# A change to a kernel

A Trainium2 kernel in Tile. Each change is traced through the code before it is run; then its result is given, and at the end why.

## The inputs

From the reference program:

~~~python
D_MODEL = 1024
BATCH = 1
SEQ = 2048
DEPTH = 1
DEC_BATCH = 1
DEC_SEQ = 256
PAST_LEN = 128
HEAD_DIM = 64
M_HEADS = 8
M_WIDTH = M_HEADS * HEAD_DIM
A_HEADS = 8
A_KV_HEADS = 2
A_WIDTH = A_HEADS * HEAD_DIM
KV_WIDTH = A_KV_HEADS * HEAD_DIM
MIX_WIDTH = M_WIDTH + A_WIDTH
N_GATES = 4 * M_HEADS
IN_COLS = 4 * M_WIDTH + N_GATES + A_WIDTH + 2 * KV_WIDTH
D_FF = 2816
CONV_W = 3
GRID_W = 64
CHUNK = 64
Q_BLOCK = 128
ROPE_THETA = 10000.0
EPS = 1e-6
kernel_name = "hybrid_mlstm_gqa_convffn_encoder"
_drawn_inputs = setup_inputs
def setup_inputs(seed: int = 0) -> dict:
    key = jax.random.key(seed)
    ks = jax.random.split(key, 20)
    nrm = jax.random.normal
    f32 = jnp.float32
    forget_bias = jnp.tile(jnp.linspace(3.0, 6.0, M_HEADS, dtype=f32), 2)
    b_gates = jnp.concatenate([
        0.1 * nrm(ks[0], (DEPTH, 2 * M_HEADS), f32),
        forget_bias[None] + 0.1 * nrm(ks[1], (DEPTH, 2 * M_HEADS), f32),
    ], axis=-1)
    conv_center = jnp.array([0.0, 1.0, 0.0], f32).reshape(1, 3, 1)
    return {
        "x_prompt": nrm(ks[2], (BATCH, SEQ, D_MODEL), f32),
        "x_sample": nrm(ks[3], (DEC_BATCH, DEC_SEQ, D_MODEL), f32),
        "w_in": nrm(ks[4], (DEPTH, D_MODEL, IN_COLS), f32) * D_MODEL ** -0.5,
        "b_gates": b_gates,
        "mh_norm_w": 1.0 + 0.05 * nrm(ks[5], (DEPTH, M_WIDTH), f32),
        "q_norm_w": 1.0 + 0.05 * nrm(ks[6], (DEPTH, HEAD_DIM), f32),
        "k_norm_w": 1.0 + 0.05 * nrm(ks[7], (DEPTH, HEAD_DIM), f32),
        "w_out": nrm(ks[8], (DEPTH, MIX_WIDTH, D_MODEL), f32) * MIX_WIDTH ** -0.5,
        "norm1_w": 1.0 + 0.05 * nrm(ks[9], (DEPTH, D_MODEL), f32),
        "norm2_w": 1.0 + 0.05 * nrm(ks[10], (DEPTH, D_MODEL), f32),
        "w_up": nrm(ks[11], (DEPTH, D_MODEL, 2 * D_FF), f32) * D_MODEL ** -0.5,
        "conv_w": conv_center + 0.3 * nrm(ks[12], (DEPTH, CONV_W, 2 * D_FF), f32),
        "conv_b": 0.01 * nrm(ks[13], (DEPTH, 2 * D_FF), f32),
        "w_down": nrm(ks[14], (DEPTH, D_FF, D_MODEL), f32) * D_FF ** -0.5,
        "final_norm_w": 1.0 + 0.05 * nrm(ks[15], (D_MODEL,), f32),
    }
def setup_inputs(seed=0):
    import zlib
    import numpy as np
    out = dict(_drawn_inputs(seed))
    spreads = {}
    factors = {'q_norm_w': 8.0, 'k_norm_w': 8.0, 'conv_b': 7.639, 'mh_norm_w': 3.215}
    for name, (base, spread) in spreads.items():
        noise = np.random.default_rng([zlib.crc32(name.encode()), seed]).standard_normal(out[name].shape)
        drawn = base * np.exp(spread * noise) if base else spread * noise
        out[name] = __import__('jax').numpy.asarray(drawn.astype(out[name].dtype))
    for name, factor in factors.items():
        out[name] = (out[name] * factor).astype(out[name].dtype)
    return out
~~~

## The kernel

This version passes the check below. Parts that the changes do not touch are left out, as marked.

~~~python
from contextlib import ExitStack, nullcontext
import numpy as np
import concourse.bass as bass
import concourse.tile as tile
from concourse import mybir
from concourse.masks import make_identity
F32 = mybir.dt.float32
F32R = mybir.dt.float32r
AF = mybir.ActivationFunctionType
ALU = mybir.AluOpType
AX = mybir.AxisListType
PSUM = bass.MemoryType.PSUM
DRAM = bass.MemoryType.DRAM
P = 128
D = 1024
NCC = D // P
T1, T2 = 2048, 256
T = T1 + T2
NT = T // P
NT1 = T1 // P
HD = 64
FF = 2816
NFC = FF // P
EPS = 1e-6
NEG = -1e30
ACOL = 2048
MPRI = 2000
STORE = "sync"
# ... lines 29 to 50 stand in the diff
QZB = 2
RWM = 4
S1B = 2
DMB = 6
KWB = 2
LEAD = 1.3
A_PAIR = 2.3
A_MAX = 0.23
A_PREP = 1.0
C_MM = 1.43
C_LEAD = 12.0
# ... lines 62 to 79 stand in the diff
LOP = ()
DLAG = 6
SEGS = ((0, NT1), (NT1, NT))
def f32(ap):
    return ap.bitcast(F32)
class Ctx:
    pass
def rstd_of(g, pool, ms, n, name):
    nc = g.nc
    r = pool.tile([P, n], F32, tag="rstd", name=name)
    nc.gpsimd.tensor_scalar(r, ms, EPS, None, ALU.add)
    g.power = nc.gpsimd.tensor_tensor(r, r, g.mhalf[:, 0:n], ALU.pow).ins
    return r
def split(g, hi, lo, src, r, col=None):
    nc = g.nc
    nc.sync.dma_start(r, src)
    nc.scalar.activation(hi, r, AF.Copy, scale=1.0 if col is None else col)
    if col is None:
        nc.vector.tensor_tensor(lo, r, f32(hi), ALU.subtract)
    else:
        nc.vector.scalar_tensor_tensor(lo, r, col, f32(hi), ALU.mult, ALU.subtract)
def load_split(g, hi, lo, src, pool, name, step, col=None, bufs=2):
    n = src.shape[-1]
    for k in range(0, n, step):
        r = pool.tile([P, step], F32, tag="raw", name=f"{name}_{k}", bufs=bufs)
        split(g, hi[:, k:k + step], lo[:, k:k + step], src[:, k:k + step], r, col)
def rstd_cols(g, sp, pp, sqs, n, ptag, name, bufs=1):
    nc = g.nc
    k = n // P
    ps = pp.tile([P, 512], F32, tag=ptag, name="rs_" + name, bufs=bufs)
    for t in range(k):
        for i, sq in enumerate(sqs):
            nc.tensor.matmul(ps[:, 504 + 2 * t:506 + 2 * t], sq[:, t * P:(t + 1) * P], g.ones, start=i == 0,
                             stop=i == len(sqs) - 1)
    r = sp.tile([P, 4], F32, tag="rcol", name="rcol_" + name)[:, 0:k]
    nc.vector.tensor_scalar(r, ps[:, 504:504 + 2 * k].rearrange("p (t o) -> p t o", o=2)[:, :, 0], EPS, None, ALU.add)
    nc.gpsimd.tensor_tensor(r, r, g.mhalf[:, 0:k], ALU.pow)
    return ps, r
def rstd_rows(g, ps, r, n):
    for t in range(n // P):
        g.nc.tensor.matmul(ps[:, t * P:(t + 1) * P], r[:, t:t + 1].to_broadcast([P, P]), g.ident, start=True, stop=True)
    return ps[:, 0:n]
def rstd_bc(g, sp, pp, sqs, n, ptag, name, bufs=1):
    return rstd_rows(g, *rstd_cols(g, sp, pp, sqs, n, ptag, name, bufs), n)
def phase_a(g, tc, sw, st_x, after_x, after_mm, after_pj, wm):
    nc = g.nc
    with ExitStack() as st:
        sp = st.enter_context(tc.tile_pool(name="a_s", bufs=2, reuse_waits="tile"))
        cp = st.enter_context(tc.tile_pool(name="a_c", bufs=1, reuse_waits="tile"))
        pp = st.enter_context(tc.tile_pool(name="a_p", bufs=2, space=PSUM, reuse_waits="tile"))
        st_f = st.enter_context(ExitStack())
        wp = st_f.enter_context(tc.tile_pool(name="a_w", bufs=1, reuse_waits="tile"))
        sf = st_f.enter_context(tc.tile_pool(name="a_f", bufs=2, reuse_waits="tile"))
        st_j = st.enter_context(ExitStack())
        pj_ = st_j.enter_context(tc.tile_pool(name="a_j", bufs=2, space=PSUM, reuse_waits="tile"))
        sx = st_x.enter_context(tc.tile_pool(name="a_x", bufs=2, side="right", reuse_waits="tile"))
        pp.tile([P, 2, P], F32R, tag="pk", name="place_pk")
# ... lines 137 to 141 left out
        ws = [wp.tile([P, 2, 800], F32R, name=f"w_a{c}") for c in range(NCC)]
        nTs = {}
        order = list(range(NT1, NT)) + list(range(NT1))
        first = [sw.tile([P, D], F32, tag="w", name=f"first{k}", bufs=WB) for k in range(8)]
        xw = [first[k].rearrange("p (c t) -> p c t", c=NCC) for k in range(NX0)]
        xs = {}
        def front_a(i):
            n = order.index(i)
            x = xw[n] if n < NX0 else sx.tile([P, NCC, P], F32, tag="x", name=f"x{i}", bufs=3)
            nc.sync.dma_start(x, g.xT[i])
            xq = sx.tile([P, NCC, P], F32, tag="xq", name=f"xq{i}", bufs=2)
            nc.scalar.activation(xq, x, AF.Square, scale=1.0 / 32.0)
            sq = sf.tile([P, P], F32, tag="sq", name=f"sq{i}")
            if n == 0:
                nc.vector.tensor_reduce(sq, xq.rearrange("p c t -> p t c"), AX.X, ALU.add)
            else:
                for k in (4, 2):
                    nc.gpsimd.tensor_tensor(xq[:, 0:k], xq[:, 0:k], xq[:, k:2 * k], ALU.add)
# ... lines 160 to 188 left out
        def tables2(n):
            eng = nc.gpsimd if n.start else nc.vector
# ... lines 191 to 194 left out
        def mm(*tiles):
            pjs = [pj_.tile([P, 1024], F32, tag="pj", name=f"pj{i}", bufs=2) for i in tiles]
            cols = ((0, 512), (512, 800))
# ... lines 198 to 208 left out
        def post_a(i, pj):
# ... lines 210 to 220 left out
            xq = sp.tile([P, 10, HD], F32, tag="t2", name=f"qkq{i}", bufs=2)
            nc.scalar.activation(xq, qk, AF.Square, scale=0.125)
            ms = sp.tile([P, 10], F32, tag="ms10", name=f"ms10_{i}")
            nc.vector.tensor_reduce(ms, xq, AX.X, ALU.add)
            return qk, rstd_of(g, sp, ms, 10, f"rqk{i}")
        def post_b(i, qk, r):
# ... lines 227 to 229 left out
            t1 = sp.tile([P, 10, HD], F32, tag="t1", name=f"t1_{i}", bufs=1)
            t2 = sp.tile([P, 10, HD], F32, tag="t2", name=f"t2_{i}", bufs=2)
# ... lines 232 to 247 left out
        def gates(i0, n):
            f = g.gtm[:, i0:i0 + n, 1, :]
            t4 = sp.tile([P, 4, 4, 16], F32, tag="t4", name=f"t4_{i0}", bufs=1)
# ... lines 251 to 325 left out
        for _ in steps[0]:
            pass
        post2(order[-1], prev)
def gate_math(g, tc):
# ... lines 330 to 332 left out
    for (c0, c1) in SEGS:
# ... lines 334 to 337 left out
    with ExitStack() as st:
        sp = st.enter_context(tc.tile_pool(name="g_s", bufs=1, side="right", reuse_waits="tile"))
        pp = st.enter_context(tc.tile_pool(name="g_p", bufs=1, space=PSUM, side="right", reuse_waits="tile"))
# ... lines 341 to 349 left out
        end = (select("e_last", [[0, P]], -(P - 1), 1), select("e_first", [[0, P]], 0, -1))
# ... lines 351 to 368 left out
        nm = sp.tile([P, 2, NT, 8], F32, name="nm")
        nc.vector.tensor_tensor(nm, b.rearrange("p n b h -> p b n h"), mt, ALU.subtract)
        pe = []
        for d in range(2):
            pe.append(pp.tile([P, 2, NT, 8], F32, tag="pb" if d else "pt", name=f"pe{d}"))
# ... lines 374 to 378 left out
        for d in range(2):
            nc.vector.tensor_copy(nml[:, d], pe[d][:, 1])
            for (c0, c1) in SEGS:
                dst, src = (slice(c0 + 1, c1), slice(c0, c1 - 1))[::1 - 2 * d]
# ... lines 383 to 389 left out
        nc.scalar.activation(tok(3), mt, AF.Exp, scale=-1.0)
# ... lines 391 to 408 left out
def attention(g, tc, s1, s2, pp):
    nc = g.nc
    sp = s1
# ... lines 412 to 422 left out
    def load_kv(grp, k0, k1, after=None):
# ... lines 424 to 426 left out
        sp = s2 if n == NT1 else s1
# ... lines 428 to 466 left out
        grp, s.qs, k0, k1 = hbs[n]
# ... lines 468 to 473 left out
        s.nm = "%d_%d" % s.qs[0][0:2]
        qz = qzs.pop(n)
        pq = pp.tile([P, 512], F32R, tag="sc", name="pq" + s.nm)
# ... lines 477 to 486 left out
    def maxstep(s):
        t, z0 = s.todo.pop(0)
        w = min(512, s.nk * P - z0 * 512)
        ps = pp.tile([P, 512], F32, tag="sc", name=f"px{s.nm}_{t}_{z0}")
# ... lines 491 to 499 left out
        pr = pp.tile([P, 512], F32, tag="sc", name="pr" + s.nm)
# ... lines 501 to 504 left out
    def scores(s, kp):
        N = s.N
        parts = []
        for z in range(2):
            ps = pp.tile([P, 512], F32, tag="sc", name=f"ps{s.nm}_{kp}_{z}")[:, 0:N]
# ... lines 510 to 520 left out
    def values(s, kp, parts):
        N = s.N
# ... lines 523 to 529 left out
    def fin1(s):
        N = s.N
        s.o1 = sp.tile([HD, 512], F32, tag="o1", name="o1" + s.nm, bufs=2)
        s.rs = sp.tile([HD, 512], F32, tag="rs", name="rs" + s.nm, bufs=1)
# ... lines 534 to 541 left out
    def fin3(s):
        N = s.N
# ... lines 544 to 614 left out
def mlstm(g, tc, s1, sp, sw, sn, pj_, pm):
# ... lines 616 to 622 left out
    def weights(p):
# ... lines 624 to 630 left out
        s.kT, s.qb, s.va, s.C, s.kw = [], [], [], [], {}
        for i in range(NT):
            s.C.append(sp.tile([P, 2, 65], F32, tag="C", name=f"C{p}_{i}", bufs=NT))
        for b in range(NB):
            s.kT.append(s1.tile([P, BT], F32, tag="kT", name=f"mkT{p}_{b}", bufs=NB))
            s.qb.append(s1.tile([P, 2, 2, P], F32, tag="qb", name=f"qb{p}_{b}", bufs=NB))
            s.va.append(s1.tile([P, 2, 2, 65], F32, tag="va", name=f"va{p}_{b}", bufs=NB))
# ... lines 638 to 644 left out
        nm = f"{s.p}_{b}"
# ... lines 646 to 668 left out
        nm = f"{s.p}_{b}"
# ... lines 670 to 699 left out
        nm = f"{s.p}_{b}"
# ... lines 701 to 711 left out
    def upd(s, i):
        nm = f"{s.p}_{i}"
        kw = s.kw.pop(i)
        pu = pm.tile([P, 2, 130], F32, tag="m", name="mu" + nm)
        lo, hi = SEGS[0] if i < NT1 else SEGS[1]
# ... lines 717 to 725 left out
        for (c0, c1) in SEGS:
# ... lines 727 to 753 left out
    def out_b(s, i, o):
        nm = f"{s.p}_{i}"
# ... lines 756 to 766 left out
        o.s1 = sp.tile([P, 2, 2, 65], F32, tag="s1", name="s1" + nm, bufs=S1B)
        nc.vector.tensor_tensor(o.s1, pI.rearrange("p h d e -> p d h e"),
                                tm[:, i, 2, :, s.hs].unsqueeze(3).to_broadcast([P, 2, 2, 65]), ALU.mult)
    def out_c(s, i, o):
        nm = f"{s.p}_{i}"
        s1 = o.s1
# ... lines 773 to 785 left out
        ms = sp.tile([P, 2], F32, tag="mms", name="mms" + nm, bufs=4)
# ... lines 787 to 796 left out
        nm = f"{s.p}_{i}"
# ... lines 798 to 820 left out
    def out_steps(s):
        os_ = {}
        s.og = {}
        for i in range(NT + DLAG):
            if s.p == LASTP and i % 2 == 0 and i < NT:
                proj_qo(s, i // 2)
            if DLAG <= i:
                with tc.high_priority(offset=MPRI):
                    out_d(s, i - DLAG, os_.pop(i - DLAG))
# ... lines 830 to 844 left out
    for p in range(4):
        with tc.high_priority(offset=MPRI):
            recur(s)
        outs = out_steps(s)
        if p < 3:
            s2 = weights(p + 1)
            ps = proj_steps(s2)
            for _ in range(4):
                yield next(outs)
            while True:
                a, b = next(outs, None), next(ps, None)
                if a is None and b is None:
                    break
                yield (a or 0) + (b or 0)
            s = s2
        else:
            yield from outs
def phase_c(g, sn, sp, pp, wps):
# ... lines 863 to 866 left out
    def weights(k, c):
        w = wps[k].tile([P, 2, 512], F32R, tag="w", name=f"wo{c}_{k}", bufs=WB)
        wo[k].append(w)
        if k == 0:
            t = g.raw.tile([P, 512], F32, tag="raw", name=f"ro{c}_{k}", bufs=2)
        else:
            if c % 4 == 0:
                stage.append(sp.tile([P, 4, 512], F32, tag="x", name=f"ro{c}_{k}", bufs=2))
            t = stage[-1][:, c % 4]
        split(g, w[:, 0, :], w[:, 1, :], g.w_out[0, c * P:c * P + P, 512 * k:512 * k + 512], t)
    def loads(n, b):
        mx = []
        x = sp.tile([P, NCC, BT], F32, tag="x", name=f"cx{b}", bufs=2)
        for z in range(4):
            for o in range(2):
                c = 2 * z + o
                if n % 2:
                    m = sp.tile([P, 2, BT], F32R, tag="mx", name=f"cmx{b}_{c}", bufs=MXB)
                else:
                    m = sn.tile([P, 2, BT], F32R, tag="nT", name=f"cmx{b}_{c}", bufs=NTB)
                nc.sync.dma_start(f32(m[:, 1]), g.mix_d[b, :, c])
                nc.scalar.activation(m[:, 0], f32(m[:, 1]), AF.Copy)
                nc.vector.tensor_tensor(m[:, 1], f32(m[:, 1]), f32(m[:, 0]), ALU.subtract)
                mx.append(m)
        for t in range(2):
            nc.sync.dma_start(x[:, :, t * P:(t + 1) * P], g.xT[2 * b + t])
        return x, mx
    def mm(b, z, mx, po):
        for o in range(2):
            n = slice(((2 * z + o) % 4) * P, ((2 * z + o) % 4 + 1) * P)
            for c in range(NCC):
                for k, (a, h) in enumerate(((0, 0), (0, 1), (1, 0))):
                    nc.tensor.matmul(po[:, o], wo[z // 2][c][:, a, n], mx[c][:, h, :],
                                     start=(c == 0 and k == 0), stop=(c == NCC - 1 and k == 2))
                if c % 4 == 3:
                    yield
    def post(b, z, x, po, acc):
# ... lines 904 to 910 stand in the diff
            nc.gpsimd.tensor_tensor(acc, acc, q, ALU.add)
    def tail_a(b, x, acc):
        nc.gpsimd.tensor_tensor(acc[:, 0], acc[:, 0], acc[:, 1], ALU.add)
        return rstd_cols(g, sp, pp, [acc[:, 0]], BT, "r", f"c{b}")
    def tail_b(b, x, ps, r):
        r = rstd_rows(g, ps, r, BT)
        for z in range(NCC):
            nc.vector.scalar_tensor_tensor(x[:, z], x[:, z], g.n2w[:, z:z + 1], r, ALU.mult, ALU.mult)
            if z % 4 == 3:
                g.st.dma_start(g.n2_d[:, z - 3:z + 1, b * BT:(b + 1) * BT], x[:, z - 3:z + 1])
        g.normed.add(b)
    for k in range(2):
        for c in range(NCC):
            weights(k, c)
    sums = list(range(NCC // 2))
    order = (*range(NB - 2), NB - 1, NB - 2)
# ... lines 927 to 929 left out
    for n, b in enumerate(order):
        x, mx = nxt
        for z in range(4):
            if z == 1 and n + 1 < NB:
                yield 2 * order[n + 1], C_MM
                nxt = loads(n + 1, order[n + 1])
            po = pp.tile([P, 2, BT], F32, tag="po", name=f"po{b}_{z}")
            for k, _ in enumerate(mm(b, z, mx, po)):
                if z == 1 and k == 0 and prev is not None:
                    tail_b(*prev)
                if z < 3 or k < 3:
                    yield None, C_MM
            if z == 0:
                if prev is not None:
# ... lines 944 to 950 stand in the diff
        tail_b(*prev[0:2], *tail_a(*prev))
    g.c_end = end
OPS = ("11", "21", "t2", "t1", "t3", "22", "t4")
EARLY, LATE = OPS[:3], OPS[3:]
def n2_ops(pool, b, which):
    return {k: pool.tile([P, NCC // 2, 2, NH], F32R, tag="n" + k, name=f"n{k}_{b}", bufs=1) for k in which}
def n2_load(g, ops, b, k, engs=("vector", "vector")):
    nc = g.nc
    n = (DT[b + 1] - DT[b]) // 2
    if k[0] == "t":
        i, h = SUMS[k]
        src = g.n2t_d[b, i, :, :, h]
    else:
        t = DT[b] + n * (int(k[1]) - 1)
        src = g.n2_d[:, NCC // 2 * (int(k[0]) - 1):, t:t + n]
    for z in range(0, NCC // 2, 2):
        hi, lo = (ops[k][:, z:z + 2, a, 0:n] for a in range(2))
        nc.sync.dma_start(f32(lo), src[:, z:z + 2, 0:n])
# ... lines 969 to 1021 stand in the diff
            nc.vector.tensor_tensor(o, p, q, ALU.add)
        copy(u11, p1)
# ... lines 1024 to 1053 stand in the diff
        ops.update(late)
        cp = st.enter_context(tc.tile_pool(name="d_c", bufs=1, reuse_waits="tile"))
        cw = cp.tile([P, 4, 2 * NFC], F32, name="cw")
# ... lines 1057 to 1062 stand in the diff
                ops = n2_ops(s1, b, EARLY)
# ... lines 1064 to 1078 stand in the diff
                    nc.scalar.activation(u[:, 0:NC], carry[:, jj, :], AF.Copy)
                if b < ND - 1:
                    nc.scalar.activation(carry[:, jj, :], u[:, BLK:NW], AF.Copy)
                y = sa.tile([P, BLK], F32, tag="y", name=f"y{b}_{jj}", bufs=YB)
                nc.scalar.activation(y, u[:, 1:1 + BLK], AF.Identity, scale=cw[:, 1, jj:jj + 1], bias=cw[:, 3, jj:jj + 1])
                cut = T1 - b * BLK
                if cut < BLK:
                    yc = sp.tile([P, 2], F32, tag="yc", name=f"yc{b}_{jj}", bufs=2)
                    nc.scalar.activation(yc, y[:, cut - 1:cut + 1], AF.Copy)
                for k, (s, e) in ((0, (0 if b else 1, BLK)), (2, (0, BLK if b < ND - 1 else BLK - 1))):
                    nc.vector.scalar_tensor_tensor(y[:, s:e], u[:, s + k:e + k], cw[:, k, jj:jj + 1], y[:, s:e],
                                                   ALU.mult, ALU.add)
                if cut < BLK:
                    for t, k in ((cut - 1, 0), (cut, 2)):
# ... lines 1093 to 1195 stand in the diff
    g.nc = nc
    g.st = getattr(nc, STORE)
    g.__dict__.update(aps)
    with ExitStack() as st:
        dp = st.enter_context(tc.tile_pool(name="dram", bufs=1, space=DRAM))
        kp = st.enter_context(tc.tile_pool(name="konst", bufs=1))
        def pool(stack, name, **kw):
            return stack.enter_context(tc.tile_pool(name=name, reuse_waits="tile", **kw))
        def dram(name, shape):
            setattr(g, name, dp.tile(shape, F32, name=name))
        dram("n1_d", [NB, P, NCC, 2, 2, P])
# ... lines 1207 to 1213 stand in the diff
        dram("nm_d", [NT, 16, P])
        dram("og_d", [4, NB, P, 2, P])
        g.ident = kp.tile([P, P], F32, name="ident")
        make_identity(nc, g.ident)
        g.identr = kp.tile([P, P], F32R, name="identr")
        nc.vector.tensor_copy(g.identr, g.ident)
        g.mhalf = kp.tile([P, 16], F32, name="mhalf")
        nc.gpsimd.memset(g.mhalf, -0.5)
        g.ones = kp.tile([P, 2], F32, name="ones")
        nc.gpsimd.memset(g.ones, 1.0)
        nw = kp.tile([P, 3, NCC], F32, name="nw")
        nc.sync.dma_start(nw, g.norms)
        g.n1w, g.n2w, g.fw = (nw[:, k] for k in range(3))
        s_wo = st.enter_context(ExitStack())
        with ExitStack() as s2:
            ab = pool(s2, "ab", bufs=1)
            g.tm = ab.tile([P, NT, 4, 2, 8], F32, name="tm")
            g.dec = ab.tile([P, 4, 2, NT], F32, name="dec")
            sw = pool(s_wo, "m_w", bufs=1, side="right")
            g.raw = pool(s_wo, "m_r", bufs=2, side="right")
            s_m = s2.enter_context(ExitStack())
            with ExitStack() as s3:
                rp = pool(s3, "rowp", bufs=1)
                g.rows = rp.tile([40, 2, T], F32, name="rows")
# ... lines 1238 to 1240 left out
                def after_mm():
                    g.sm = pool(s_m, "m_s", bufs=2, side="right")
                def after_pj():
                    g.pj = pool(s_m, "m_j", bufs=MJ, space=PSUM, side="right")
                g.wm0 = []
                def wm(c):
                    w = sw.tile([P, 2, 512], F32R, tag="w", name=f"wm0_{c}", bufs=WB)
                    load_split(g, w[:, 0, :], w[:, 1, :], g.w_m[0, c], g.raw, f"rm0_{c}", RST, g.n1w[:, c:c + 1], bufs=2)
                    g.wm0.append(w)
                phase_a(g, tc, sw, s3.enter_context(ExitStack()), after_x, after_mm, after_pj,
                        [lambda c=c: wm(c) for c in range(NCC)])
                gate_math(g, tc)
            sm2 = pool(s_m, "m_o", bufs=2, side="right")
            pm = pool(s_m, "m_p", bufs=MB, space=PSUM, side="right")
            sk = pool(s2, "b_k", bufs=1)
            sa = pool(s2, "b_s", bufs=2)
            pa = pool(s2, "b_p", bufs=SCB, space=PSUM)
            def after_m():
                s_m.close()
                swo = pool(s_wo, "wo", bufs=1, side="right")
                sc = pool(s_wo, "c_s", bufs=2, side="right")
# ... lines 1262 to 1282 stand in the diff
def run_both(g, tc, a, m, after_m):
    nm = (NT * 6 + 1) + 2 * (NT * 8.7 + 4) + (NT * 5.7 + 4) + NT * OW3
    g.mixed = set()
    g.alone = False
    da, dm = next(a), 0.0
    with ExitStack() as st:
        while dm is not None:
            if da is None or dm > nm - M_END or dm * g.a_total < LEAD * da * nm:
                s = next(m, None)
                dm = None if s is None else dm + s
            else:
                s = next(a, None)
                da = None if s is None else da + s
        c = after_m()
        g.alone = True
        st.enter_context(tc.manual_schedule(engines={mybir.EngineType.PE}))
# ... lines 1299 to 1301 left out
        while da is not None:
            while have >= cost and (need is None or need in g.mixed):
# ... lines 1304 to 1307 left out
            da = None if s is None else da + s
# ... lines 1309 to 1318 left out
_OUTS = [("yT", (NCC, P, T))]
def layout(inputs):
    x = np.concatenate([inputs["x_prompt"][0], inputs["x_sample"][0]], axis=0)
    w_in = inputs["w_in"][0]
    def col(v):
        return v.reshape(-1, P).T
    w_m = w_in[:, :ACOL].reshape(NCC, P, 4, 4, P).transpose(3, 0, 1, 2, 4)
    w_m = np.concatenate([w_m[:LASTP], w_m[LASTP:][:, :, :, [1, 2, 0, 3]]], axis=0)
    arrays = {
# ... lines 1328 to 1330 left out
        "w_up": inputs["w_up"][0].reshape(NCC, P, 2 * NFC, P).transpose(2, 1, 0, 3),
# ... lines 1332 to 1336 left out
    for n in ("b_gates", "q_norm_w", "k_norm_w", "w_out", "w_down"):
        arrays[n] = inputs[n]
    return {n: np.ascontiguousarray(a) for n, a in arrays.items()}
def kernel(**inputs):
# ... lines 1341 to 1352 left out
    y = np.ascontiguousarray(r.results[0]["yT"].reshape(D, T).T)
    return y[None, :T1], y[None, T1:]
~~~

## The check

Each version is built for the chip and then run in the instruction-level simulator with its race detector on. The run must end, and the outputs must be finite and agree with the reference within bounds. A version can fail by a data race, a semaphore race, a deadlock, NaN or inf, wrong values, a read of memory that it has not written, or a refusal by the build. The simulator fills memory that was never written with NaN and refuses most reads of bytes that still belong to an earlier tile. Tile gives a tile its slot at its first write; tiles of one tag take their slots in the order in which the code first writes them, while other ready work may be reordered; a deadlock over slots is found when the kernel is built.

## Change 1, to the kernel above

~~~diff
--- before.py
+++ after.py
@@ -29,22 +29,24 @@
 SCB = 4
 MB = 2
 MJ = 1
-BLK = 768
+BLK = 1152
 BT = 256
 NB = T // BT
 NTB = 8
-WU = 5
+WU = 4
 NX0 = 2
 MXE = 4
 LASTP = 3
 OW3 = 3
 OTB = 3
 MXB = 8
-LAGO = 2
-AB = 3
-NH = 386
+NH = 580
 NW = 2 * NH + 1
-DT = (0, 2 * NH, 2 * NH + BLK, T)
+DT = (0, 2 * NH, T)
+HB = BLK // 2
+TW = T // 2
+NP = NFC // 2
+CG = 384
 APRI = 1000
 WB = 8
 RST = 512
@@ -62,18 +64,17 @@
 C_ALL = 172.0
 M_END = 16
 MXZ = 1
-WD = 4
 YB = 3
 UB = 3
 RW = 4
-PO = 4
-PB = 4
+WR = 13
+TR = 4
+TG = 4
+WA = 2
 PHB = 6
 PLB = 6
 PLAG = 2
-ZT = 3
 SG = 3
-RS = 2
 V, G = "vector", "gpsimd"
 P0 = ((V, G),) * 4
 P1 = ((V, G),) * 7
@@ -904,7 +905,7 @@
         xz = x[:, 2 * z:2 * z + 2]
         nc.vector.tensor_tensor(xz, po, xz, ALU.add)
         if z % 2:
-            g.st.dma_start(g.x1_d[b, :, 2 * z - 2:2 * z + 2], x[:, 2 * z - 2:2 * z + 2])
+            g.st.dma_start(g.x1_d[:, 2 * z - 2:2 * z + 2, b * BT:(b + 1) * BT], x[:, 2 * z - 2:2 * z + 2])
         q = acc if z == 0 else sp.tile([P, 2, BT], F32, tag="sq", name=f"csq{b}_{z}", bufs=1)
         nc.scalar.activation(q, xz, AF.Square, scale=1.0 / 32.0)
         if z:
@@ -944,7 +945,7 @@
                     prev = (*prev[0:2], *tail_a(*prev))
                 acc = sp.tile([P, 2, BT], F32, tag="acc", name=f"cacc{b}", bufs=1)
             post(b, z, x, po, acc)
-            if n > 4 and sums:
+            if (n, z) > (5, 0) and sums:
                 n2_sums(g, sp, 0, sums.pop(0), tag="rn", bufs=2)
         prev = (b, x, acc)
     def end():
@@ -969,53 +970,61 @@
         nc.scalar.activation(hi, f32(lo), AF.Copy)
         getattr(nc, engs[z // 2]).tensor_tensor(lo, f32(lo), f32(hi), ALU.subtract)
 SUMS = {"t1": (0, 0), "t3": (0, 1), "t4": (1, 0), "t2": (1, 1)}
-def n2_sums(g, pool, b, c, engs=("gpsimd",) * 4, tag="raw", bufs=RW):
+def n2_sums(g, pool, b, c, engs=("gpsimd",) * 4, tag="tc", bufs=3):
     nc = g.nc
     n = (DT[b + 1] - DT[b]) // 2
-    rs = []
-    for k in range(2):
-        r = pool.tile([P, D if tag == "raw" else 2 * NH], F32, tag=tag, name=f"rn{b}_{c}_{k}", bufs=bufs)[:, 0:2 * n]
-        r = r.rearrange("p (h t) -> p h t", h=2)
-        nc.sync.dma_start(r, g.n2_d[:, c + NCC // 2 * k, DT[b]:DT[b + 1]].rearrange("p (h t) -> p h t", h=2))
-        rs.append(r)
-    (b11, b12), (b21, b22) = ((r[:, 0], r[:, 1]) for r in rs)
-    for eng, (o, p, q) in zip(engs, ((b11, b12, b11), (b12, b22, b12), (b22, b22, b11), (b21, b21, b22))):
-        getattr(nc, eng).tensor_tensor(o, p, q, ALU.subtract)
-    for k in range(2):
-        g.st.dma_start(g.n2t_d[b, k, :, c, :, 0:n], rs[k])
-def up_load(g, s1, b, jj):
-    rs = [s1.tile([P, D], F32, tag="raw", name=f"ru{b}_{jj + k}", bufs=RW) for k in range(2)]
-    for k, r in enumerate(rs):
-        g.nc.sync.dma_start(r, g.w_up[jj + k].rearrange("p c n -> p (c n)"))
-    return rs
-def up_start(g, s1, ps, ops, b, jj, rs=None):
+    m = n // 2
+    for z in range(2):
+        rs = []
+        for k in range(2):
+            r = pool.tile([P, NH], F32, tag=tag, name=f"rn{b}_{c}_{z}_{k}", bufs=bufs)[:, 0:n]
+            r = r.rearrange("p (h t) -> p h t", h=2)
+            src = g.n2_d[:, c + NCC // 2 * k, DT[b]:DT[b + 1]].rearrange("p (h t) -> p h t", h=2)
+            nc.sync.dma_start(r, src[:, :, z * m:z * m + m])
+            rs.append(r)
+        (b11, b12), (b21, b22) = ((r[:, 0], r[:, 1]) for r in rs)
+        for eng, (o, p, q) in zip(engs, ((b11, b12, b11), (b12, b22, b12), (b22, b22, b11), (b21, b21, b22))):
+            getattr(nc, eng).tensor_tensor(o, p, q, ALU.subtract)
+        for k in range(2):
+            nc.gpsimd.dma_start(g.n2t_d[b, k, :, c, :, z * m:z * m + m], rs[k])
+def up_load(g, pool, b, jj, k):
+    r = pool.tile([P, D], F32, tag="raw", name=f"ru{b}_{jj + k}", bufs=2)
+    g.nc.sync.dma_start(r, g.w_up[jj + k].rearrange("p c n -> p (c n)"))
+    return r
+def banks(g, pool, name):
+    k = g.nbank = g.nbank + 1
+    return pool.tile([P, 2, 512], F32, tag=f"p{k % 2}", name=name, bufs=1)
+def up_start(g, s1, bank, ops, b, jj, rs=None):
     nc = g.nc
     n = (DT[b + 1] - DT[b]) // 2
+    m = n // 2
     nm = f"{b}_{jj}"
-    r1, r2 = rs or up_load(g, s1, b, jj)
+    r1 = rs or up_load(g, s1, b, jj, 0)
     h = D // 2
-    a11, a12, a21, a22 = r1[:, 0:h], r1[:, h:D], r2[:, 0:h], r2[:, h:D]
-    t1, t2, t4 = (s1.tile([P, h], F32, tag="tmp", name=f"tw{k}_{nm}", bufs=3) for k in (1, 2, 4))
-    def bank(k):
-        return ps.tile([P, 512], F32, tag="p", name=f"p{k}_{nm}", bufs=PB)[:, 0:n]
+    a11, a12 = r1[:, 0:h], r1[:, h:D]
     def mul(p, k, src, add=False):
         w = s1.tile([P, 2, NCC // 2, P], F32R, tag="wu", name=f"wu{k}_{nm}", bufs=WU)
         hi, lo = (w[:, a].rearrange("p c n -> p (c n)") for a in range(2))
         nc.scalar.activation(hi, src, AF.Copy)
         nc.vector.tensor_tensor(lo, src, f32(hi), ALU.subtract)
-        for c in range(NCC // 2):
-            for i, (aa, bb) in enumerate(((0, 0), (0, 1), (1, 0))):
-                nc.tensor.matmul(p, w[:, aa, c, :], ops[k][:, c, bb, 0:n], start=c == 0 and i == 0 and not add,
-                                 stop=c == NCC // 2 - 1 and i == 2, skip_group_check=add)
-    p1, p2 = bank("a"), bank("b")
+        for z in range(2):
+            for c in range(NCC // 2):
+                for i, (aa, bb) in enumerate(((0, 0), (0, 1), (1, 0))):
+                    nc.tensor.matmul(p[:, z], w[:, aa, c, :], ops[k][:, c, bb, z * m:z * m + m],
+                                     start=c == 0 and i == 0 and not add, stop=c == NCC // 2 - 1 and i == 2,
+                                     skip_group_check=add)
+    p1, p2 = bank("a" + nm)[:, :, 0:m], bank("b" + nm)[:, :, 0:m]
     mul(p1, "11", a11)
     mul(p2, "21", a12)
-    nc.gpsimd.tensor_tensor(t1, a21, a22, ALU.add)
-    nc.gpsimd.tensor_tensor(t2, t1, a11, ALU.subtract)
-    nc.gpsimd.tensor_tensor(a21, a11, a21, ALU.subtract)
-    nc.gpsimd.tensor_tensor(t4, a12, t2, ALU.subtract)
-    def rest(u1, u2):
-        u11, u12, u21, u22 = u1[:, 0:n], u1[:, n:2 * n], u2[:, 0:n], u2[:, n:2 * n]
+    def rest(u1, u2, sr):
+        r2 = up_load(g, sr, b, jj, 1)
+        a21, a22 = r2[:, 0:h], r2[:, h:D]
+        t1, t2, t4 = (sr.tile([P, h], F32, tag="tmp", name=f"tw{k}_{nm}", bufs=3) for k in (1, 2, 4))
+        nc.gpsimd.tensor_tensor(t1, a21, a22, ALU.add)
+        nc.gpsimd.tensor_tensor(t2, t1, a11, ALU.subtract)
+        nc.gpsimd.tensor_tensor(a21, a11, a21, ALU.subtract)
+        nc.gpsimd.tensor_tensor(t4, a12, t2, ALU.subtract)
+        u11, u12, u21, u22 = (u[:, k * n:k * n + n].rearrange("p (z t) -> p z t", z=2) for u in (u1, u2) for k in range(2))
         def copy(o, p):
             nc.scalar.activation(o, p, AF.Copy)
         def add(o, p, q):
@@ -1024,30 +1033,39 @@
         add(u11, p2, u11)
         mul(p1, "t2", t2, True)
         copy(u12, p1)
-        p3 = bank("c")
+        p3 = bank("c" + nm)[:, :, 0:m]
         mul(p3, "t1", t1)
         copy(u21, p3)
         mul(p1, "t3", a21, True)
-        copy(u22, p1)
-        add(u22, u22, u21)
+        add(u22, p1, u21)
         mul(p3, "22", t4, True)
         add(u12, p3, u12)
         mul(p1, "t4", a22, True)
         copy(u21, p1)
     return rest
-def phase_d(g, tc, s1, pd, ops, first):
+DOPS = ("11", "t2", "21", "t3", "t1", "22", "t4")
+def down_sums(g, s1, gi):
+    nc = g.nc
+    h = D // 2
+    r1, r2 = (s1.tile([P, D], F32, tag="raw", name=f"rd{gi}_{k}", bufs=2) for k in range(2))
+    for k, r in enumerate((r1, r2)):
+        nc.sync.dma_start(r, g.w_down[0, (2 * gi + k) * P:(2 * gi + k + 1) * P, :])
+    t1, t2, t4 = (s1.tile([P, h], F32, tag="tmp", name=f"td{k}_{gi}", bufs=3) for k in (1, 2, 4))
+    nc.gpsimd.tensor_tensor(t1, r1[:, h:D], r2[:, h:D], ALU.add)
+    nc.gpsimd.tensor_tensor(t2, t1, r1[:, 0:h], ALU.subtract)
+    nc.gpsimd.tensor_tensor(r1[:, h:D], r1[:, 0:h], r1[:, h:D], ALU.subtract)
+    nc.gpsimd.tensor_tensor(t4, r2[:, 0:h], t2, ALU.subtract)
+    for k, t in enumerate((r1[:, 0:h], t2, r2[:, 0:h], r1[:, h:D], t1, t4, r2[:, h:D])):
+        nc.gpsimd.dma_start(g.s_d[k, gi], t)
+def phase_u(g, tc, s1, pd, ops, first):
     nc = g.nc
     ND = T // BLK
-    KB = BLK // BT
     groups = [list(range(j, j + 2)) for j in range(0, NFC, 2)]
     with ExitStack() as st:
+        sr = st.enter_context(tc.tile_pool(name="d_2", bufs=1, reuse_waits="tile"))
         sa = st.enter_context(tc.tile_pool(name="d_a", bufs=1, reuse_waits="tile"))
         sl = st.enter_context(tc.tile_pool(name="d_l", bufs=1, reuse_waits="tile"))
         sp = st.enter_context(tc.tile_pool(name="d_s", bufs=2, reuse_waits="tile"))
-        pp = st.enter_context(tc.tile_pool(name="d_p", bufs=2, space=PSUM, reuse_waits="tile"))
-        def acc_tiles(b):
-            return [sa.tile([P, KB, BT], F32, tag=f"acc{c}", name=f"acc{b}_{c}", bufs=1) for c in range(NCC)]
-        acc0 = acc_tiles(0)
         late = n2_ops(sl, 0, LATE)
         for k, e in zip(LATE, P0):
             n2_load(g, late, 0, k, engs=e)
@@ -1057,6 +1075,8 @@
         nc.sync.dma_start(cw, g.conv)
         NC = NW - BLK
         carry = cp.tile([P, 2 * NFC, NC], F32, name="carry")
+        def bank(nm):
+            return banks(g, pd[(g.nbank + 1) // 2 % 2], "p" + nm)
         for b in range(ND):
             nn = DT[b + 1] - DT[b]
             if b:
@@ -1064,15 +1084,11 @@
                 ops.update(n2_ops(sl, b, LATE))
                 for k, e in zip(OPS, P1):
                     n2_load(g, ops, b, k, engs=e)
-            accs = []
-            for c, a in enumerate(acc_tiles(b) if b else acc0):
-                nc.sync.dma_start(a, g.x1_d[KB * b:KB * b + KB, :, c].rearrange("k p t -> p k t"))
-                accs.append(a.rearrange("p k t -> p (k t)"))
             def up(j):
-                rest = first.pop() if first else up_start(g, s1, pd, ops, b, j)
+                rest = first.pop(0) if first else up_start(g, s1, bank, ops, b, j)
                 us = [sp.tile([P, NW], F32, tag="u", name=f"u{b}_{j + k}", bufs=UB) for k in range(2)]
                 o = NC if b else 1
-                rest(*(u[:, o:o + nn] for u in us))
+                rest(*(u[:, o:o + nn] for u in us), sr)
                 return [conv(j + k, u) for k, u in enumerate(us)]
             def conv(jj, u):
                 if b:
@@ -1093,103 +1109,181 @@
                         nc.scalar.activation(y[:, t:t + 1], u[:, t + k:t + k + 1], AF.Identity,
                                              scale=cw[:, k, jj:jj + 1], bias=yc[:, t - cut + 1:t - cut + 2])
                 return y
-            def finish(z0, z1):
-                end = b == ND - 1
-                if not end:
-                    sq = sa.tile([P, 4, BLK // 2], F32, tag="act", name=f"dsq{b}_{z0}", bufs=AB)
-                sm = sp.tile([P, BLK // 2], F32, tag="sm", name=f"sm{b}_{z0}", bufs=1)[:, 0:z1 - z0]
-                sms = [sm]
-                for c in range(NCC):
-                    a = accs[c][:, z0:z1]
-                    if c == 0:
-                        q = sm
-                    elif end:
-                        q = sa.tile([P, BLK], F32, tag="y", name=f"dsq{b}_{z0}_{c}", bufs=YB)[:, 0:z1 - z0]
-                    else:
-                        q = sq[:, c % 4, 0:z1 - z0]
-                    nc.scalar.activation(q, a, AF.Square, scale=1.0 / 32.0)
-                    if c < NCC - RS or not end:
-                        if c:
-                            nc.gpsimd.tensor_tensor(sm, sm, q, ALU.add)
-                    else:
-                        sms.append(q)
-                    nc.scalar.activation(a, a, AF.Copy, scale=g.fw[:, c:c + 1])
-                r = rstd_bc(g, sp, pd if end else pp, sms, z1 - z0, "p" if end else "po", f"d{b}_{z0}", bufs=PB if end else PO)
-                def out(c):
-                    a = accs[c][:, z0:z1]
-                    nc.vector.tensor_tensor(a, a, r, ALU.mult)
-                    g.st.dma_start(g.yT[c, :, b * BLK + z0:b * BLK + z1], a)
-                return [lambda c=c: out(c) for c in range(NCC)]
-            def down(nm, acts, wds, order, fin=False):
-                for (c, z0, z1) in order:
-                    po = pp.tile([P, 512], F32, tag="po", name=f"pd{b}_{nm}_{c}_{z0}", bufs=PO)[:, 0:z1 - z0]
-                    for j in range(len(acts)):
-                        for k, (aa, bb) in enumerate(((0, 0), (0, 1), (1, 0))):
-                            nc.tensor.matmul(po, wds[j][c // 4][:, aa, c % 4 * P:(c % 4 + 1) * P], acts[j][:, bb, z0:z1],
-                                             start=(j == 0 and k == 0), stop=(j == len(acts) - 1 and k == 2))
-                    nc.vector.tensor_tensor(accs[c][:, z0:z1], po, accs[c][:, z0:z1], ALU.add)
-                    end = b == ND - 1 and z1 == BLK
-                    if outs and c >= LAGO and not end:
-                        outs.pop(0)()
-                    if fin and c == NCC - 1:
-                        if end:
-                            outs.extend(finish(z0, z1))
-                        else:
-                            while outs:
-                                outs.pop(0)()
-                            outs.extend(finish(z0, z1))
-                        if b < ND - 1 or z1 == BLK:
-                            while outs:
-                                outs.pop(0)()
-            def cols(n, cmajor=False):
-                zs = [(BLK * z // n, BLK * (z + 1) // n) for z in range(n)]
-                return [(c, *z) for c in range(NCC) for z in zs] if cmajor else [(c, *z) for z in zs for c in range(NCC)]
-            outs = []
-            pend = None
+            def store(k, gi, t):
+                nc.gpsimd.dma_start(g.a_d[gi // TG][DOPS.index(k), :, gi % TG, b * HB:(b + 1) * HB], t)
             for gi, gr in enumerate(groups):
-                acts, wds = [], []
-                last = gi == len(groups) - 1 and b == ND - 1
                 if b < ND - 1 and SG <= gi < SG + NCC // 2:
-                    n2_sums(g, s1, b + 1, gi - SG)
+                    n2_sums(g, sp, b + 1, gi - SG)
                 ygs = up(gr[0] + NFC)
                 for y in ygs:
                     nc.scalar.activation(y, y, AF.Silu)
                 yas = up(gr[0])
-                def spare(k):
-                    return n2_ops(s1, ND, [k])[k].rearrange("p c a n -> p (c a n)")
-                for k, j in enumerate(gr):
-                    nc.vector.tensor_tensor(yas[k], yas[k], ygs[k], ALU.mult)
-                    if last and k:
-                        act = spare(EARLY[2])[:, 0:2 * BLK].rearrange("p (a t) -> p a t", a=2)
-                    else:
-                        act = sa.tile([P, 2, BLK], F32R, tag="act", name=f"act{b}_{j}", bufs=AB)
-                    nc.scalar.activation(act[:, 0, :], yas[k], AF.Copy)
-                    nc.vector.tensor_tensor(act[:, 1, :], yas[k], f32(act[:, 0, :]), ALU.subtract)
-                    acts.append(act)
-                    r = s1.tile([P, D], F32, tag="raw", name=f"rd{b}_{j}", bufs=RW)
-                    nc.sync.dma_start(r, g.w_down[0, j * P:(j + 1) * P, :])
-                    if last:
-                        w = spare(EARLY[k])[:, 0:2 * D].rearrange("p (z a n) -> p z a n", z=2, a=2)
-                    wd = []
-                    for z in range(2):
-                        wd.append(w[:, z] if last else sp.tile([P, 2, D // 2], F32R, tag="wd", name=f"wd{b}_{j}_{z}", bufs=WD))
-                        nc.scalar.activation(wd[z][:, 0], r[:, z * 512:(z + 1) * 512], AF.Copy)
-                        nc.vector.tensor_tensor(wd[z][:, 1], r[:, z * 512:(z + 1) * 512], f32(wd[z][:, 0]), ALU.subtract)
-                    wds.append(wd)
-                if last:
-                    o = cols(3)
-                    down(gi - 1, pend[0], pend[1], o[0:ZT * NCC])
-                    for z in range(ZT):
-                        down(gi, acts, wds, o[z * NCC:(z + 1) * NCC], True)
-                    if ZT < 3:
-                        down(gi, pend[0] + acts, pend[1] + wds, o[ZT * NCC:], True)
-                    pend = None
-                else:
-                    if pend is not None:
-                        down(gi - 1, *pend, cols(2, True))
-                    pend = (acts, wds)
-            if pend is not None:
-                down(gi, *pend, cols(2), True)
+                for y, yg in zip(yas, ygs):
+                    nc.vector.tensor_tensor(y, y, yg, ALU.mult)
+                b11, b12, b21, b22 = (y[:, k * HB:(k + 1) * HB] for y in yas for k in range(2))
+                t1, t2, t4 = (sp.tile([P, NH], F32, tag="tc", name=f"tc{k}_{b}_{gi}", bufs=3)[:, 0:HB] for k in (1, 2, 4))
+                store("11", gi, b11)
+                nc.gpsimd.tensor_tensor(t1, b12, b11, ALU.subtract)
+                nc.gpsimd.tensor_tensor(t2, b22, t1, ALU.subtract)
+                for k, t in (("t2", t2), ("21", b21), ("t1", t1)):
+                    store(k, gi, t)
+                nc.gpsimd.tensor_tensor(b12, b22, b12, ALU.subtract)
+                nc.gpsimd.tensor_tensor(t4, b21, t2, ALU.subtract)
+                for k, t in (("t3", b12), ("22", b22), ("t4", t4)):
+                    store(k, gi, t)
+                if b:
+                    down_sums(g, sr, gi)
+def phase_e(g, tc, pd):
+    nc = g.nc
+    h = D // 2
+    G3 = TW // CG
+    with ExitStack() as st:
+        sw = st.enter_context(tc.tile_pool(name="e_w", bufs=1, reuse_waits="tile"))
+        sc = st.enter_context(tc.tile_pool(name="e_c", bufs=1, reuse_waits="tile"))
+        quad = {k: sc.tile([P, 4, TW], F32, name="c%d%d" % k) for k in ((0, 0), (0, 1), (1, 1))}
+        sx = st.enter_context(tc.tile_pool(name="e_t", bufs=1, reuse_waits="tile"))
+        sd = st.enter_context(tc.tile_pool(name="e_d", bufs=1, reuse_waits="tile"))
+        quad[1, 0] = sd.tile([P, 4, TW], F32, name="c10")
+        sy = st.enter_context(tc.tile_pool(name="e_x", bufs=1, reuse_waits="tile"))
+        def halves(t):
+            lo, hi = t[:, 1], t[:, 0]
+            nc.scalar.activation(hi, f32(lo), AF.Copy)
+            nc.vector.tensor_tensor(lo, f32(lo), f32(hi), ALU.subtract)
+        def weight(i, p):
+            k = DOPS[i]
+            w = sw.tile([P, 2, h], F32R, tag="w", name=f"we{k}_{p}", bufs=WR)
+            nc.sync.dma_start(f32(w[:, 1]), g.s_d[i, p])
+            halves(w)
+            return w
+        TS = [(p, min(p + TG, NP)) for p in range(0, NP, TG)]
+        def acts(i, z, q):
+            p0, p1 = TS[q]
+            t = sx.tile([P, 2, TG, CG], F32R, tag="t", name=f"te{DOPS[i]}_{z}_{q}", bufs=TR)[:, :, 0:p1 - p0]
+            nc.sync.dma_start(f32(t[:, 1]), g.a_d[q][i, :, :, z * CG:(z + 1) * CG])
+            halves(t)
+            return t
+        def spans(hf, z):
+            r, c = [], z * CG
+            while c < (z + 1) * CG:
+                b, o = divmod(c, HB)
+                n = min(HB - o, (z + 1) * CG - c)
+                r.append((c - z * CG, n, b * BLK + hf * HB + o))
+                c += n
+            return r
+        def C(o, hf):
+            return quad[o, hf]
+        def resid(o, hf, z):
+            x = sy.tile([P, 4, CG], F32, tag="x", name=f"xe{o}{hf}_{z}", bufs=2)
+            for c, n, t in spans(hf, z):
+                nc.sync.dma_start(x[:, :, c:c + n], g.x1_d[:, 4 * o:4 * o + 4, t:t + n])
+            a = C(o, hf)[:, :, z * CG:(z + 1) * CG]
+            nc.gpsimd.tensor_tensor(a, a, x, ALU.add)
+        sms = {}
+        def squares(o, hf, z, ms=(0, 1, 2, 3)):
+            q = sy.tile([P, 4, CG], F32, tag="x", name=f"qe{o}{hf}_{z}_{ms[0]}", bufs=2)[:, 0:len(ms)]
+            nc.scalar.activation(q, C(o, hf)[:, ms[0]:ms[-1] + 1, z * CG:(z + 1) * CG], AF.Square, scale=1.0 / 32.0)
+            return [q[:, m] for m in range(len(ms))]
+        def collect(hf, z, qs):
+            if (hf, z) not in sms:
+                sms[hf, z] = sy.tile([P, CG], F32, tag=f"sm{hf}{z}", name=f"sm{hf}{z}")
+                nc.gpsimd.tensor_tensor(sms[hf, z], qs[0], qs[1], ALU.add)
+                qs = qs[2:]
+            for q in qs:
+                nc.gpsimd.tensor_tensor(sms[hf, z], sms[hf, z], q, ALU.add)
+        def norm(hf, z, extra=()):
+            ps = banks(g, pd[(g.nbank + 1) // 2 % 2], f"r{hf}_{z}")
+            sqs = [sms[hf, z], *extra]
+            k = CG // P
+            for t in range(k):
+                for i, sq in enumerate(sqs):
+                    nc.tensor.matmul(ps[:, 1, 2 * t:2 * t + 2], sq[:, t * P:(t + 1) * P], g.ones, start=i == 0,
+                                     stop=i == len(sqs) - 1)
+            r = sy.tile([P, 4], F32, tag="rcol", name=f"rcol{hf}_{z}", bufs=2)[:, 0:k]
+            nc.vector.tensor_scalar(r, ps[:, 1, 0:2 * k].rearrange("p (t o) -> p t o", o=2)[:, :, 0], EPS, None, ALU.add)
+            nc.gpsimd.tensor_tensor(r, r, g.mhalf[:, 0:k], ALU.pow)
+            r = rstd_rows(g, ps[:, 0], r, CG)
+            for c in range(NCC):
+                a = C(c // 4, hf)[:, c % 4, z * CG:(z + 1) * CG]
+                nc.vector.scalar_tensor_tensor(a, a, g.fw[:, c:c + 1], r, ALU.mult, ALU.mult)
+                for c0, n, t in spans(hf, z):
+                    g.st.dma_start(g.yT[c, :, t:t + n], a[:, c0:c0 + n])
+        UPD = {"11": [((0, 0), None)], "t2": [((0, 1), (0, 0))], "21": [((0, 0), (0, 0))], "t3": [((1, 0), (0, 1))],
+               "t1": [((0, 1), (0, 1)), ((1, 1), (1, 0))], "22": [((0, 1), (0, 1))], "t4": [((1, 0), (1, 0))]}
+        ws, ts = {}, {}
+        wq = [(i, p) for i in range(7) for p in range(NP)]
+        tq = [(i, z, q) for i in range(7) for z in range(G3) for q in range(len(TS))]
+        def fetch_w(n):
+            while wq and n > 0:
+                k = wq.pop(0)
+                ws[k] = weight(*k)
+                n -= 1
+        def fetch_t(n):
+            while tq and n > 0:
+                k = tq.pop(0)
+                ts[k] = acts(*k)
+                n -= 1
+        fetch_w(WA)
+        fetch_t(2)
+        late = []
+        for i, k in enumerate(DOPS):
+            for z in range(G3):
+                end = i == 6 and z == G3 - 1
+                ps = [banks(g, pd[(g.nbank + 1) // 2 % 2], f"e{k}_{z}_{m}")[:, :, 0:CG] for m in range(2)]
+                def mul(p, ms):
+                    w, t = ws[i, p], ts[i, z, p // TG][:, :, p % TG]
+                    for m in ms:
+                        for n, (aa, bb) in enumerate(((0, 0), (0, 1), (1, 0))):
+                            nc.tensor.matmul(ps[m // 2][:, m % 2], w[:, aa, m * P:(m + 1) * P], t[:, bb],
+                                             start=p == 0 and n == 0, stop=p == NP - 1 and n == 2)
+                def update(m):
+                    for (o, hf), src in UPD[k]:
+                        a = C(o, hf)[:, 2 * m:2 * m + 2, z * CG:(z + 1) * CG]
+                        if src is None:
+                            nc.scalar.activation(a, ps[m], AF.Copy)
+                        else:
+                            nc.vector.tensor_tensor(a, ps[m], C(*src)[:, 2 * m:2 * m + 2, z * CG:(z + 1) * CG], ALU.add)
+                if end:
+                    fetch_t(1)
+                    while late:
+                        late.pop(0)()
+                    qs = []
+                    for m in range(2):
+                        for p in range(NP):
+                            mul(p, (2 * m, 2 * m + 1))
+                        update(m)
+                        q = squares(1, 0, z, (2 * m, 2 * m + 1))
+                        if m:
+                            qs = q
+                        else:
+                            collect(0, z, q)
+                    norm(0, z, qs)
+                    continue
+                for p in range(NP):
+                    if p % TG == 0:
+                        fetch_t(1)
+                    mul(p, range(4))
+                    if i == 0 and z == 0 or z == G3 - 1:
+                        fetch_w(1)
+                    if late and p % 3 == 2:
+                        late.pop(0)()
+                while late:
+                    late.pop(0)()
+                for m in range(2):
+                    update(m)
+                if k == "21":
+                    late.append(lambda z=z: resid(0, 0, z))
+                    late.append(lambda z=z: collect(0, z, squares(0, 0, z)))
+                if k == "t1":
+                    late.append(lambda z=z: resid(1, 1, z))
+                    late.append(lambda z=z: resid(0, 1, z))
+                    late.append(lambda z=z: resid(1, 0, z))
+                    late.append(lambda z=z: collect(1, z, squares(1, 1, z)))
+                if k == "22":
+                    late.append(lambda z=z: collect(1, z, squares(0, 1, z)))
+                    late.append(lambda z=z: norm(1, z))
+                if k == "t4":
+                    late.append(lambda z=z: collect(0, z, squares(1, 0, z)))
+                    late.append(lambda z=z: norm(0, z))
 def body(tc, aps, phases="abcd"):
     nc = tc.nc
     g = Ctx()
@@ -1207,7 +1301,9 @@
         dram("n2_d", [P, NCC, T])
         dram("n2t_d", [len(DT) - 1, 2, P, NCC // 2, 2, NH])
         dram("mix_d", [NB, P, NCC, BT])
-        dram("x1_d", [NB, P, NCC, BT])
+        dram("x1_d", [P, NCC, T])
+        g.a_d = [dp.tile([7, P, min(TG, NP - p), TW], F32, name=f"a_d{p}") for p in range(0, NP, TG)]
+        dram("s_d", [7, NP, P, D // 2])
         dram("q_d", [NT, P, 8, P])
         dram("k_d", [2, P, T])
         dram("v_d", [2, 2, P, NT, HD])
@@ -1262,21 +1358,25 @@
                 pc = pool(s_wo, "c_p", bufs=2, space=PSUM, side="right")
                 return phase_c(g, g.sn, sc, pc, (sw, swo))
             rest = run_both(g, tc, attention(g, tc, sa, sk, pa), mlstm(g, tc, g.sm, sm2, sw, g.sn, g.pj, pm), after_m)
+        s5 = st.enter_context(ExitStack())
+        pd = [pool(s5, "d_u", bufs=1, space=PSUM)]
+        g.nbank = -1
         with ExitStack() as s2:
             s1 = pool(s2, "d_1", bufs=2)
-            pd = pool(s2, "d_u", bufs=2, space=PSUM)
             ops = n2_ops(s1, 0, EARLY)
-            rs = up_load(g, s1, 0, NFC)
+            rs = up_load(g, s1, 0, NFC, 0)
             todo = [lambda k=k: n2_load(g, ops, 0, k) for k in EARLY]
             for _ in rest:
                 if todo:
                     todo.pop(0)()
             for f in todo:
                 f()
-            first = [up_start(g, s1, pd, ops, 0, NFC, rs)]
+            first = [up_start(g, s1, lambda nm: banks(g, pd[(g.nbank + 1) // 2 % 2], "p" + nm), ops, 0, NFC, rs)]
             g.c_end()
             s_wo.close()
-            phase_d(g, tc, s1, pd, ops, first)
+            pd.append(pool(s5, "d_v", bufs=1, space=PSUM))
+            phase_u(g, tc, s1, pd, ops, first)
+        phase_e(g, tc, pd)
         for n in list(aps):
             if n.startswith("dbg_"):
                 nc.sync.dma_start(aps[n], getattr(g, n[4:])[:])
~~~

### Trace

1. The hunks, in order.
- Constants: `BLK` 1152, `WU` 4, `NH` 580, `NW` 1161, `DT` (0, 1160, 2304), `HB` 576, `TW` 1152, `NP` 11, `CG` 384, `WR` 13, `TR` 4, `TG` 4, `WA` 2.
- `post`: `x1_d` is stored as [P, NCC, T].
- `phase_c`: `n2_sums` now starts at `(n, z) > (5, 0)`.
- `n2_sums`: two column halves, tag "tc" or "rn", stores issued from gpsimd.
- `up_load`, `banks`, `up_start`: two-bank PSUM tiles with tags p0/p1, each product split by `z`, `r2` and tmp moved into `rest`.
- `down_sums`: seven weight operands go to `s_d`.
- `phase_u`: pool `d_2`, seven activation operands go to `a_d`, `down` and `finish` removed.
- `phase_e`: new down projection, residual, final norm.
- `body`: new DRAM tiles, PSUM pools `d_u` and `d_v`.

2. Are the reads of `n2_d` covered? Block 0 needs tokens 0..1159, which are BT blocks 0 to 4 (up to 1280). `tail_b` for block 4 runs at n=5, z=1, k=0, before `post`. The condition first holds at (5,1), so the four sums run at (5,1), (5,2), (5,3), (6,0), all after that store. With n=580, m=290, `r` is [P,2,290] and fits `NH`. Tag "rn" has two tiles live per `z` and `bufs=2`. Block 1 (n=572, m=286) runs at gi 3..6, after `g.c_end()`.

3. PSUM rotation. `nbank` starts at -1. The pool index `(g.nbank + 1) // 2 % 2` gives 0,0,1,1 and the tag gives p0,p1,p0,p1. That is four slots of two banks, eight banks in all. The first `up_start` takes k=0,1, both in `pd[0]`, the only pool present then. It needs four banks beside `c_p`, as the old `PB = 4` did. `d_v` opens after `s_wo.close()`.
An `up` takes three tiles: a=k, b=k+1, c=k+2. The next a (k+3) takes the fourth slot. The next b reuses the slot of the old `p1`, whose last read is `copy(u21, p1)`, earlier in code. No two live tiles share a slot.

4. Accumulation with `add=True`. Each `z` writes its own bank, `p[:, z]`, with 290 columns of 512. The Trainium skill, PSUM — Partial Sum Buffer, states that a first matmul clears the written-bits of its own bank only. So `start` at z=1 leaves z=0 intact, and later adds land on set bits. `add(u22, p1, u21)` reads one PSUM input and equals the old copy followed by the add.

5. Tile slots in `phase_u`. Tag "raw" in `s1` holds `r1` until `a11`, `a12` are read in `rest`; two slots suffice. In `sr`, `rest` uses one raw tile and three tmp tiles, while `down_sums` uses two and three. All their readers come earlier in code than the next first writes.
Tag "wu" with 4 slots holds tiles that die after their own matmuls. Tag "y" keeps `bufs=YB` of 3: both `ygs` are live when `yas[0]` takes the third slot and `yas[1]` needs a fourth.

6. Does that deadlock? `up(gr[0])` returns `[conv(j + k, u) ...]`, so `yas[1]` is first written before `tensor_tensor(y, y, yg, mult)` in code. It needs the slot of `ygs[0]`, whose last reader is `yas[0] * ygs[0]`. That product needs only `conv` of `yas[0]`, so it can be reordered ahead. The removed code had this same order with `YB = 3`, which agrees with the count.
What is new is that `yas[0]` and `yas[1]` stay live until the sums. The next group's `ygs[0]` takes the slot freed by `ygs[1]`, and its `ygs[1]` waits on the `store` calls of `yas[0]`. Those depend only on this group, so no cycle forms.

7. Convolution indices. NC = 1161 − 1152 = 9. At b=0 `rest` writes u[1:1161], and the carry takes u[1152:1161]. At b=1, nn = 1144 gives u[9:1153], with u[0:9] from the carry. The centre tap reads u[1:1153]. The right tap with e=1151 reads up to u[1152]. `cut` = 896 < 1152 only at b=1. Every read column has a writer.

8. Winograd algebra of `phase_e`. The weights are S11=`r1[0:h]`, S21=`r1[h:]`, S12=`r2[0:h]`, S22=`r2[h:]`. `s_d` holds S11, s2, S12, s3, s1, s4=S12−s2, S22, matching `DOPS`. The activations are T1=b12−b11, T2=b22−T1, T3=b22−b12, and "t4"=b21−T2, which is the negated T4.
- "11": C00=P1. "t2": C01=P1+P6. "21": C00=P1+P2. "t3": C10=C01+P7.
- "t1": C01+=P5, and C11=C10+P5. "22": C01+=P3. "t4": C10+=S22·(b21−T2).
All four match the standard form. `ps[m]` read twice by vector in "t1" is legal.

9. Residual timing. `resid(0,0,z)` follows "21", after "t2" has read C00. `resid(1,0,z)` runs from `late` after the "t1" update has read C10 for that z. `collect(1)` gathers C11 and then C01 after "22". `collect(0)` gathers C00 and C10. At the end, `late` drains first, and `norm(0, 2, qs)` adds the last two squares through the matmul.
`spans(hf, 1)` gives (0,192,hf·576+384) and (192,192,1152+hf·576), which matches `a_d` column `b*HB`.

10. Slots in `phase_e`. Weights: 2 are fetched at the start and 11 during (i=0, z=0), 13 in total, equal to `WR`. At z=2 each fetch follows `mul(p)` and reuses the slot of (i,p). The total of 77 empties the queue at i=5.
Activations: three tiles per (i,z) with a lookahead of 2. The fetch at use index j takes the slot of j−2, already consumed. In the `end` trip all three tiles are live within 4 slots. `a_d[2]` holds 3 rows, matching `0:p1 - p0`.
PSUM: `norm` called from `late` during a `mul` loop takes k+2 while `ps` holds k and k+1. In the end trip `norm` runs twice without touching those two slots.

11. SBUF in `phase_e`, bytes per partition: weights 13×4096=53248, quads 4×18432=73728, acts 4×12288=49152, x 12288, sm 6×1536=9216 (18432 is not needed, pool `bufs=1`), rcol about 64. The sum is about 197,700, under roughly 212,992.

12. SBUF in `phase_u`: seven operands at 18560 = 129920, `s1` raw 8192, wu 16384, `sr` 8192+6144, y 13824, u 3×4644=13932, tc 6960, cw 704, carry 1584, yc 64. The sum is 205,900, plus padding and `konst` at about 1,300, so near 207,300. About 5.5 KB remain under about 212,800.
During `phase_c`, `s1` grows by 3×6208 and shrinks by raw 8192, tmp 6144 and wu 4096, a net +192. "rn" shrinks by 1536. The overlap does not grow.

13. Operand legality. The gpsimd stores are fp32 to fp32 from SBUF. `halves` repeats the hi/lo split through `f32` views. GpSimd touches no PSUM tile. The fp32r matmuls have even widths 290, 286 and 384. `s_d` is written at b=1 for all 11 groups before `phase_e` reads it.

14. Weighing. No certain fault appears. The riskiest new access is the read of `n2_d` up to token 1159, closed by `(n, z) > (5, 0)`. The remaining risks are the narrow SBUF margin in `phase_u`, the pool release order around `s5` and `s_wo`, and rounding from the second Winograd level, which hi/lo splitting limits. The forecast is a pass.

Verdict before the run: it passes the check (chance of passing: 66 in 100).

### Result

The version passed the check. It also gave the right result on a Trainium2 chip.

## Why change 1 passed

A near version produced NaN or inf:

~~~text
NonfiniteError: n2_d_61 has 17408 nan elements, 23.448275862068964%
~~~

From that version to this one (the hunks that bear on the fault; 21 others are left out):

~~~diff
--- before.py
+++ after.py
@@ -946,5 +946,5 @@
                 acc = sp.tile([P, 2, BT], F32, tag="acc", name=f"cacc{b}", bufs=1)
             post(b, z, x, po, acc)
-            if n > 4 and sums:
+            if (n, z) > (5, 0) and sums:
                 n2_sums(g, sp, 0, sums.pop(0), tag="rn", bufs=2)
         prev = (b, x, acc)
~~~

The most fragile place is the read of `g.n2_d` by `n2_sums` for block 0. `NH = 580` widens it to tokens 0..1159, which reaches BT block 4 (tokens 1024..1279). `tail_b` stores that block only under `if z == 1 and k == 0 and prev is not None`, at n = 5. The rule comes from the code: a DRAM read must be traced after the store that fills it, since a load traced earlier has no writer to wait for. The line `if (n, z) > (5, 0) and sums:` moves the first call to (5, 1), after that `tail_b`.

The near version kept `if n > 4 and sums:`, so its first call came at (5, 0). The message names `n2_d` but no instruction. The failing read is likely the second-half load, which covers tokens 290..579 and 870..1159. Tokens 1024..1159 are 136 unwritten columns, and 136 × 128 = 17408. The load holds 128 × 580 = 74240 elements, which gives 23.448%. Both figures match the message.

The original kernel was safe with `n > 4` because `NH = 386` ended the read at token 771, in block 3, which was stored at n = 4. The near version on a chip: not run.

The trace in hindsight. Step 2 decided it: it placed the store of block 4 at n=5, z=1 and the first sum at (5,1). That is the fault the near version shows.

Step 6 rested on a guess that Tile moves `yas[0] * ygs[0]` ahead, and on the removed code having the same order. Step 12 estimated padding. Step 13's even-width remark cites no rule.

The pass settles the doubts of step 14 and step 6: the SBUF margin, the release order of `s5` and `s_wo`, the rounding, and the three slots of tag "y".

To carry over. When a change widens the token range that an overlapped consumer loads from a DRAM scratch tile, recompute which producer block holds the last token. Then check that the load is traced after that block's store.
